# A change to a kernel

A Trainium2 kernel in raw Bass. Each change is traced through the code before it is run; then its result is given, and at the end why.

## The inputs

From the reference program:

~~~python
D_MODEL = 1024
BATCH = 1
SEQ = 1024
DEPTH = 2
DEC_BATCH = 8
DEC_SEQ = 8
PAST_LEN = 4096
PAGE_SIZE = 128
HEAD_DIM = 64
GMLP_HEADS = 8
GMLP_WIDTH = GMLP_HEADS * HEAD_DIM
CHUNK = 128
ATTN_HEADS = 8
KV_HEADS = 2
GQA_GROUP = ATTN_HEADS // KV_HEADS
ATTN_WIDTH = ATTN_HEADS * HEAD_DIM
KV_WIDTH = KV_HEADS * HEAD_DIM
WINDOW = 128
ROPE_THETA = 10000.0
MIX_WIDTH = GMLP_WIDTH + ATTN_WIDTH
IN_WIDTH = 2 * GMLP_WIDTH + ATTN_WIDTH + 2 * KV_WIDTH
D_FF = 2816
CONV_WIDTH = 3
LN_EPS = 1e-5
DEEPNORM_ALPHA = (2.0 * DEPTH) ** 0.25
DEEPNORM_BETA = (8.0 * DEPTH) ** -0.25
NEG_INF = -1e30
kernel_name = "hybrid_gmlp_swa_sink_convffn_deepnorm_step"
_drawn_inputs = setup_inputs
def setup_inputs(seed: int = 0) -> dict:
    key = jax.random.key(seed)
    ks = jax.random.split(key, 24)
    def nrm(k, shape, scale):
        return jax.random.normal(k, shape, jnp.float32) * scale
    return {
        "x_prompt": nrm(ks[0], (BATCH, SEQ, D_MODEL), 1.0),
        "x_sample": nrm(ks[1], (DEC_BATCH, DEC_SEQ, D_MODEL), 1.0),
        "cache_swa_k": nrm(ks[2], (DEPTH, DEC_BATCH, WINDOW, KV_HEADS, HEAD_DIM), 1.0),
        "cache_swa_v": nrm(ks[3], (DEPTH, DEC_BATCH, WINDOW, KV_HEADS, HEAD_DIM), 1.0),
        "cache_conv": nrm(ks[4], (DEPTH, DEC_BATCH, CONV_WIDTH - 1, 2 * D_FF), 1.0),
        "w_in": nrm(ks[5], (DEPTH, D_MODEL, IN_WIDTH), D_MODEL ** -0.5),
        "gmlp_ln_g": 1.0 + nrm(ks[6], (DEPTH, GMLP_HEADS, HEAD_DIM), 0.02),
        "gmlp_ln_b": nrm(ks[7], (DEPTH, GMLP_HEADS, HEAD_DIM), 0.02),
        "w_spatial": nrm(ks[8], (DEPTH, GMLP_HEADS, CHUNK, CHUNK), 0.5 * CHUNK ** -0.5),
        "b_spatial": 1.0 + nrm(ks[9], (DEPTH, GMLP_HEADS, CHUNK), 0.02),
        "attn_sinks": nrm(ks[10], (DEPTH, ATTN_HEADS), 0.5),
        "w_out": nrm(ks[11], (DEPTH, MIX_WIDTH, D_MODEL), MIX_WIDTH ** -0.5 * DEEPNORM_BETA),
        "ln1_g": 1.0 + nrm(ks[12], (DEPTH, D_MODEL), 0.02),
        "ln1_b": nrm(ks[13], (DEPTH, D_MODEL), 0.02),
        "w_up": nrm(ks[14], (DEPTH, D_MODEL, 2 * D_FF), D_MODEL ** -0.5),
        "conv_w": nrm(ks[15], (DEPTH, CONV_WIDTH, 2 * D_FF), CONV_WIDTH ** -0.5),
        "conv_b": nrm(ks[16], (DEPTH, 2 * D_FF), 0.02),
        "w_down": nrm(ks[17], (DEPTH, D_FF, D_MODEL), D_FF ** -0.5 * DEEPNORM_BETA),
        "ln2_g": 1.0 + nrm(ks[18], (DEPTH, D_MODEL), 0.02),
        "ln2_b": nrm(ks[19], (DEPTH, D_MODEL), 0.02),
    }
def setup_inputs(seed=0):
    import zlib
    import numpy as np
    out = dict(_drawn_inputs(seed))
    spreads = {}
    factors = {'gmlp_ln_g': 2.733,
     'gmlp_ln_b': 2.867,
     'b_spatial': 8.0,
     'attn_sinks': 8.0,
     'conv_b': 6.132}
    for name, (base, spread) in spreads.items():
        noise = np.random.default_rng([zlib.crc32(name.encode()), seed]).standard_normal(out[name].shape)
        drawn = base * np.exp(spread * noise) if base else spread * noise
        out[name] = __import__('jax').numpy.asarray(drawn.astype(out[name].dtype))
    for name, factor in factors.items():
        out[name] = (out[name] * factor).astype(out[name].dtype)
    return out
~~~

## The kernel

This version passes the check below. Parts that the changes do not touch are left out, as marked.

~~~python
from contextlib import ExitStack
import numpy as np
import concourse.bass as bass
from concourse import mybir
F32 = mybir.dt.float32
F32R = mybir.dt.float32r
ACT = mybir.ActivationFunctionType
ALU = mybir.AluOpType
AX = mybir.AxisListType
P = 128
D, SEQ, DEPTH, DB, DS = 1024, 1024, 2, 8, 8
HD, HEADS, KV, WINDOW, PAST = 64, 8, 2, 128, 4096
DFF = 2816
NS = DB * DS
T = SEQ + NS
KD = D // P
HK = KD // 2
NB = SEQ // P
HT = SEQ // 2
HS = NS // 2
HW_ = HT + HS
CH = [(0, 384), (384, 768), (768, T)]
INT = 14
NZ = 10
# ... lines 25 to 27 left out
T_ZV, T_K, T_V, T_ZU, T_Q = 0, 4, 5, 6, 10
# ... lines 29 to 31 left out
SCALE = HD ** -0.5
# ... lines 33 to 42 left out
OUTU = len(G3) * KD
# ... lines 44 to 58 left out
        at = 1 if b == 0 else GM_V * (b - 1) + 5
    elif step == GM_V:
        at = GM_V * (b + 1) + (0 if last else 1)
    elif step <= 4 or last:
        at = GM_V * b + step
    else:
        at = GM_V * b + step + 1
# ... lines 66 to 100 left out
M_OPS = [(4, 8, 0, 3), (0, 4, 0, 3), (0, 8, 3, 4), (0, 8, 4, 5), (0, 8, 5, 8), (0, 8, 8, 9)]
M_AT = {0: (16, 0), 1: (16, P), 2: (16, 2 * P), 3: (0, 0), 4: (16, 3 * P), 5: (0, P), 6: (0, 2 * P), 7: (0, 3 * P), 8: (16, 0)}
X_TURN = (4, 6, 8)
def trunk(nc, x_prompt, x_sample, cache_k, cache_v, cache_conv, w_in, gmlp_g, gmlp_b, w_spatial,
# ... lines 105 to 108 left out
    with ctx:
        base = 16512
        cursor = [base]
        def at(name, shape, off, dt=F32):
            return nc.alloc_sbuf_tensor_at(name, shape, dt, offset=off)
# ... lines 114 to 125 left out
        ident = new("ident", [P, P])
        mask_off = cursor[0]
        mask = new("mask", [P, 3, 2 * P])
# ... lines 129 to 153 left out
        assert h_off + INT * T * 4 <= end, (h_off + INT * T * 4, end)
# ... lines 155 to 169 left out
        hT = at("hT", [P, INT, T], h_off)
# ... lines 171 to 174 left out
        zst = at("zst", [P, 4, P], f_off + 10240)
        cb = at("cb", [P, HEADS * HD], f_off + 12288)
        sq = at("sq", [P, HEADS * HD], f_off + 14336)
        BD = at("BD", [NS, HEADS, NS], f_off + 16384)
# ... lines 179 to 189 stand in the diff
        wsraw = at("wsraw", [P, HEADS, P], h_off + 13 * 4352)
        Sb = at("Sb", [P, HEADS, 2 * P], f_off)
        pTb = at("pTb", [P, 2, HEADS, P], f_off + 8192)
        kvs = at("kvs", [NS, 2 * P], a_off + 12800)
        ktok = at("ktok", [P, P], a_off + 8704)
# ... lines 195 to 200 left out
        vnew = at("vnew", [DS, DB, P], a_off + 4352)
        mix = hT[:, MIX:MIX + KD, :]
# ... lines 203 to 220 left out
        z_scr = nc.dram_tensor("z_scr", [T, D], F32, kind="Internal").ap()
        y_scr = nc.dram_tensor("y_scr", [T, D], F32, kind="Internal").ap()
        a_scr = nc.dram_tensor("a_scr", [FT, P, CV], F32, kind="Internal").ap()
        ps = ctx.enter_context(nc.psum_tensor("ps", [P, 8, 512], F32))
# ... lines 225 to 231 stand in the diff
                  "wu_landed0 wu_landed1 u_hi u_lop u_lov u_sum u_p snap_g up_mv up_in "
                  "u_u2 u_c11 u_u3 u_v u_c22 u_c21 u_c12 tap_g tap_u cv_g1 cv_g cv_u1 cv_u gelu prod a_out0 a_out1 "
                  "rows_pe rows_ev rows_out wd_landed0 wd_landed1 wd_landed2 wd_landed3 ar_landed0 ar_landed1 ar_landed2 ar_landed3 "
                  "d_hi d_lo a_hi a_lo d_used d_done gain_landed xp1 xp ln_y1 ln_y y_out0 y_out1 y_out2").split():
            S[n] = ctx.enter_context(nc.semaphore(n))
        def after(eng, name, count):
            if count > 0:
                eng.wait_ge(S[name], count)
# ... lines 240 to 254 left out
        def rows_of(t):
            return slice(P * t, P * t + tokens(t))
# ... lines 257 to 262 left out
        def m_part(op, low):
            k0, k1, t0, t1 = M_OPS[op]
            q = 8 * low
            row, col = M_AT[t0]
            return mrow[:, row + q + k0:row + q + k1, col:col + tokens(t0) * (t1 - t0)]
# ... lines 268 to 270 left out
        def block_of(f, b):
            s0 = (2 + 2 * f) % 4
            which, k0 = {B_11: (0, 0), B_12: (0, HK), B_S2: (0, 0), B_S1: (1, 0), B_22: (1, HK), B_S3: (1, HK), B_S4: (0, HK)}[b]
            return wblk[s0 + which][:, k0:k0 + HK, :]
# ... lines 275 to 281 left out
        def first_cols(t):
            return slice(max(HS, P * (t - HK)), P * (t - HK) + P)
# ... lines 284 to 288 left out
        def wc_count(l, c):
# ... lines 290 to 292 left out
            mine = [m for m in range(OUTU) if (m + 2) % 4 == slot]
# ... lines 294 to 298 left out
        def _(sp):
            sp.dma_start(ident[:], c_ident).then_inc(S["id_landed"], 16)
# ... lines 301 to 326 left out
            def up_cols(l, f):
                s0 = (2 + 2 * f) % 4
                if f == 0:
                    sp.wait_ge(S["w_lo"], l * WIO + INT + OUTU - 2)
                elif f == 1:
                    sp.wait_ge(S["w_lo"], l * WIO + INT + OUTU)
# ... lines 333 to 355 left out
            def x_rows(l, t):
                i, n = slot_of(0, t), CORD.index(t)
                if l == 0:
                    src = x_prompt[0, rows_of(t), :] if t < NB else x_sample.rearrange("b t d -> (b t) d")
                else:
                    sp.wait_ge(S[f"y_out{t % 3}"], 16 * (l * 3 - 3 + t // 3 + 1))
                    src = y_scr[rows_of(t), :]
# ... lines 363 to 368 left out
            def z_rows(l, t):
                i = slot_of(0, t)
                sp.wait_ge(S["ln_z"], c_n(l, t) + 1)
                sp.dma_start(z_scr[rows_of(t), :], rzc[i][0:tokens(t), :]).then_inc(S[f"z_out{i}"], 16)
            def z_back(l, t):
# ... lines 374 to 379 left out
                sp.dma_start(rzd[t % 3][0:tokens(t), :], z_scr[rows_of(t), :]).then_inc(S[f"rz_landed{t % 3}"], 16)
# ... lines 381 to 386 left out
            def y_rows(l, t):
                sp.wait_ge(S["ln_y"], l * NTOK + t + 1)
                if l < DEPTH - 1:
                    dst = y_scr[rows_of(t), :]
                else:
                    dst = y_prompt[0, rows_of(t), :] if t < NB else y_sample.rearrange("b t d -> (b t) d")
# ... lines 393 to 404 left out
            for b in range(NB + 1):
                if b >= XS:
                    sp.wait_ge(S["x_tr"], b - XS + 1)
                src = x_prompt[0, rows_of(b), :] if b < NB else x_sample.rearrange("b t d -> (b t) d")
# ... lines 409 to 411 left out
            def body(l):
# ... lines 413 to 418 left out
                for dst, src in ((mask[:], c_mask), (smask[:], c_smask), (selS[0:HEADS, :], c_sel)):
# ... lines 420 to 441 left out
                sp.dma_start(cosT[:], c_cos).then_inc(S["cs_landed"], 16)
                sp.dma_start(sinT[:], c_sin).then_inc(S["cs_landed"], 16)
# ... lines 444 to 447 left out
                sp.wait_ge(S["in_ev"], l * NZ + 5)
                for qd in range(4):
                    o = 32 * (qd ^ 1)
                    sp.dma_start(swk[32 * qd:32 * qd + 32, :], hT[o:o + 32, T_K, :]).then_inc(S["k_sw"], 16)
                pair_in(l, 5)
                sp.wait_ge(S["g_dve"], gm_at(l * (NB + 1), NB, 9))
                sp.dma_start(o_gv[l].rearrange("b t h d -> (b t) (h d)"), cb[0:NS, :]).then_inc(S["gv_out"], 16)
# ... lines 455 to 461 stand in the diff
                                     hT[o:o + 32, T_Q:T_Q + 4, rows_of(b)]).then_inc(S[f"q_sw{b % 2}"], 16)
                sp.wait_ge(S["in_ev"], l * NZ + 10)
                for b in range(2):
                    swap_q(b)
# ... lines 466 to 478 left out
                sp.wait_ge(S["gv_out"], 16 * (l + 1))
# ... lines 480 to 484 left out
                sp.dma_start(o_vp[l, 0].rearrange("s k d -> s (k d)"), vring[:, (NB - 1) % 2, :]).then_inc(S["kv_out"], 16)
# ... lines 486 to 498 left out
                for g in range(3):
                    for kk in range(KD):
                        c = KD * (g + 1) + kk
                        if c < OUTU:
                            out_row(l, c)
                        elif c < OUTU + 2:
                            up_cols(l, c - OUTU)
# ... lines 506 to 546 left out
            sp.wait_ge(S["gv_out"], 16 * DEPTH)
# ... lines 548 to 552 left out
        def _(pool):
            pool.memset(zero2[:], 0.0)
            pool.memset(epsT[:], EPS).then_inc(S["pad_ok"], 1)
            def lo_in(l, j):
                slot = j % 4
                pool.wait_ge(S["w_hi"], l * WIO + j + 1)
                pool.tensor_tensor(wl[j % 2][:], wraw[slot // 2][:, :, 128 * (slot % 2):128 * (slot % 2) + 128],
                                   wh[j % 2][:].bitcast(F32), ALU.subtract).then_inc(S["w_lo"], 1)
            def lo_out(l, c):
                pool.wait_ge(S["w_hi"], l * WIO + INT + c + 1)
                if c >= 2:
# ... lines 564 to 569 stand in the diff
            def sum_up(l, f, b):
                n = 4 * (l * FT + f)
                a11, a12, a21, a22 = (block_of(f, q) for q in (B_11, B_12, B_S1, B_22))
                if b == B_S1:
                    pool.wait_ge(S[f"wu_landed{f % 2}"], 32 * (l * (FT // 2) + f // 2 + 1))
                    pool.tensor_tensor(a21, a21, a22, ALU.add).then_inc(S["u_sum"], 1)
# ... lines 576 to 586 left out
            def residual(l, t):
# ... lines 588 to 590 left out
                pool.tensor_tensor(rz, rz, gain[0][0:tokens(t), :], ALU.mult).then_inc(S["xp1"], 1)
                pool.wait_ge(S["xp1"], l * NTOK + t + 1)
                pool.tensor_tensor(rz, rz, gain[1][0:tokens(t), :], ALU.add).then_inc(S["xp"], 1)
            def body(l):
                for j in range(2, 4):
                    lo_in(l, j)
                if l:
                    pool.wait_ge(S["d_done"], l * NTOK)
                pool.wait_ge(S["par_tr"], l + 1)
                pool.memset(BD[:], 0.0).then_inc(S["bd_zero"], 1)
                lo_in(l, 4)
                pool.wait_ge(S["wt_ev"], l + 1)
# ... lines 603 to 611 stand in the diff
                for b in (B_S1, B_S2, B_S4):
                    sum_up(l, 0, b)
                for b in (B_S2, B_S1, B_22):
                    lo_up(l, 0, b)
# ... lines 616 to 626 left out
                if l < DEPTH - 1:
                    lo_in(l + 1, 0)
                    lo_in(l + 1, 1)
            lo_in(0, 0)
            lo_in(0, 1)
# ... lines 632 to 634 left out
        def _(act):
            def hi_in(l, j):
# ... lines 637 to 641 left out
                if j >= 2:
                    act.wait_ge(S["in_done"], l * 3 * INT + (5 if j == 2 else 3 * (j - 1)))
# ... lines 644 to 647 left out
            def hi_out(l, c):
                act.wait_ge(S[f"wc_landed{(c + 2) % 4}"], wc_count(l, c))
                if c < 2:
                    act.wait_ge(S["in_done"], l * 3 * INT + 39 + 3 * c)
                else:
                    act.wait_ge(S["w_lo"], l * WIO + INT + c - 1)
# ... lines 654 to 656 left out
            def x_hi(l, t):
                act.wait_ge(S["x_tr"], l * NTOK + t + 1)
                src = x_bank(l, t).rearrange("p b (k t) -> p b k t", t=P)[:, :, :, 0:tokens(t)]
                act.activation(xh[:, :, rows_of(t)].rearrange("p (b k) t -> p b k t", b=2), src, ACT.Copy).then_inc(S["x_hi"], 1)
            def m_hi(l, op):
                k0, k1, t0, t1 = M_OPS[op]
                if op == 0:
                    act.wait_ge(S["in_done"], (l + 1) * 3 * INT)
# ... lines 665 to 674 left out
                act.activation(m_part(op, 0), mix[:, k0:k1, P * t0:P * t0 + tokens(t0) * (t1 - t0)], ACT.Copy).then_inc(S["m_hi"], 1)
# ... lines 676 to 684 left out
            def turned(l, t):
                act.wait_ge(S["z_tr"], c_n(l, t) + 1)
                for k in range(HK):
                    e = act.activation(mix[:, k, rows_of(t)], ps[:, 6, P * k:P * k + tokens(t)],
                                       ACT.Identity, scale=lnp[:, k:k + 1], bias=lnp[:, 8 + k:9 + k])
                e.then_inc(S["xf_ev"], 1)
            def operand_hi(l, t, part):
# ... lines 692 to 700 left out
                if t < HK:
                    act.activation(ba[:, 0:8, HS + P * t:HS + P * t + P], mix[:, :, rows_of(t)], ACT.Copy).then_inc(S["xo_hi"], 1)
                elif t < NB and part < 2:
                    cols, q = first_cols(t), 8 * part
                    act.wait_ge(S["t_sum"], ts_n(l, t, 1 + 2 * part))
                    act.activation(bt[:, 4 + q:12 + q, cols], btf[:, 24 + q:32 + q, cols], ACT.Copy).then_inc(S["xo_hi"], 1)
                elif t < NB:
                    act.activation(bt[:, 0:4, P * (t - HK):P * (t - HK) + P], mix[:, HK:KD, rows_of(t)], ACT.Copy).then_inc(S["xo_hi"], 1)
                elif part == 0:
                    act.activation(ba[:, 0:8, 0:HS], mix[:, :, SEQ:SEQ + HS], ACT.Copy).then_inc(S["xo_hi"], 1)
                elif part == 1:
                    act.wait_ge(S["t_sum"], ts_n(l, t, 7))
                    for cols in (slice(0, HS), slice(HT, HW_)):
                        e = act.activation(bt[:, 4:20, cols], btf[:, 24:40, cols], ACT.Copy)
# ... lines 715 to 745 left out
            def moves(l, f):
# ... lines 747 to 757 left out
                act.activation(x[:, :, C0:HS], zero2[:].unsqueeze(1).to_broadcast([P, 2, 2]), ACT.Copy).then_inc(S["up_in"], 1)
# ... lines 759 to 797 left out
            def body(l):
                def evac_in(p, c):
# ... lines 800 to 805 left out
                    act.wait_ge(S["in_done"], l * 3 * INT + (2 * c + p + 1 if p < 2 else 3 * p + c + 1))
                    e = act.activation(hT[:, t, a:b], ps[:, 3 * (p % 2) + c, 0:b - a], ACT.Gelu if t < 4 else ACT.Copy)
                    if c == 2:
                        e.then_inc(S["in_ev"], 1)
# ... lines 810 to 824 left out
                for b in range(NB + 1):
                    q = tokens(b)
                    n = l * (NB + 1) + b
                    act.wait_ge(S["g_dve"], gm_at(l * (NB + 1), b, 4))
                    act.activation(sq[0:q, :], cb[0:q, :], ACT.Square).then_inc(S["g_act"], 1)
                    act.wait_ge(S["g_dve"], gm_at(l * (NB + 1), b, 5))
                    act.activation(gst[0:q, 2, :], gst[0:q, 1, :], ACT.Sqrt, bias=epsT[0:q, 0:1], scale=1.0 / HD)\
                        .then_inc(S["g_act"], 1)
                    for u in (2 * b, 2 * b + 1):
                        evac_in(4 + u // 3, u % 3)
                def zu_evac(u):
                    z, (a, b) = u // 3, CH[u % 3]
                    act.wait_ge(S["in_done"], l * 3 * INT + 30 + u + 1)
                    act.activation(hT[:, T_ZU + z, a:b], ps[:, u % 2, 0:b - a], ACT.Copy).then_inc(S["zu_ev"], 1)
# ... lines 839 to 849 left out
                act.wait_ge(S["gv_out"], 16 * (l + 1))
# ... lines 851 to 854 left out
                for b in range(NB):
                    n = l * NB + b
                    for hf in range(2):
                        if hf and b:
                            o_evac(b - 1)
                        act.wait_ge(S["a_neg"], 2 * n + hf + 1)
# ... lines 861 to 863 left out
                        act.activation(ast[:, 4, 4 * hf:4 * hf + 4], ast[:, 2, 4 * hf:4 * hf + 4], ACT.Exp).then_inc(S["a_exp"], 1)
# ... lines 865 to 983 left out
        def _(dve):
# ... lines 985 to 989 left out
            def m_lo(l, op):
                k0, k1, t0, t1 = M_OPS[op]
# ... lines 992 to 994 left out
            def summed(l, which, t):
# ... lines 996 to 1003 left out
                dve.scalar_tensor_tensor(out=rz[0:q, :].rearrange("p (b n) -> p b n", n=512), in0=rz[0:q, :].rearrange("p (b n) -> p b n", n=512),
                                         scalar=ALPHA, in1=ps[0:q, 2 * i:2 * i + 2, :], op0=ALU.mult, op1=ALU.add).then_inc(S["ln_r"], 1)
# ... lines 1006 to 1011 left out
            def scaled(l, which, t):
# ... lines 1013 to 1015 left out
                if which == 0:
                    dve.wait_ge(S["ln_rs"], n + 1)
                    dve.scalar_tensor_tensor(out=nmr[0:q, i, :], in0=mv[0:q, i, 0:1], scalar=-1.0, in1=rst[0:q, i, :],
                                             op0=ALU.mult, op1=ALU.mult).then_inc(S["ln_nm"], 1)
# ... lines 1020 to 1034 left out
            def sum_third(l, t):
                cols = first_cols(t)
                right = slice(HT + cols.start, HT + cols.stop)
                dve.tensor_tensor(btf[:, 32:36, cols], mix[:, HK:KD, right], mix[:, 0:HK, right], ALU.subtract).then_inc(S["t_sum"], 1)
            def operand_sums(l, t):
                if t < NB:
                    cols = first_cols(t)
# ... lines 1042 to 1059 left out
            def operand_lo(l, t, part):
                dve.wait_ge(S["xo_hi"], xo_n(l, t, part))
                if t < HK:
                    cols = slice(HS + P * t, HS + P * t + P)
                    dst, src, hi = ba[:, 8:16, cols], mix[:, :, rows_of(t)], ba[:, 0:8, cols]
                elif t < NB and part < 2:
                    cols, q = first_cols(t), 8 * part
                    dst, src, hi = bt[:, 24 + q:32 + q, cols], btf[:, 24 + q:32 + q, cols], bt[:, 4 + q:12 + q, cols]
                elif t < NB:
                    cols = slice(P * (t - HK), P * (t - HK) + P)
# ... lines 1070 to 1072 left out
                elif part == 1:
                    cols = slice(HT, HW_)
                    dve.tensor_tensor(bt[:, 24:40, cols], btf[:, 24:40, cols], bt[:, 4:20, cols].bitcast(F32), ALU.subtract)
                    cols = slice(0, HS)
# ... lines 1077 to 1098 left out
            def joined(l, f, out):
# ... lines 1100 to 1104 left out
                if out == "c11":
                    dve.wait_ge(S["snap_g"], n + 1)
                    dve.tensor_tensor(g1, first(f), done(B_12), ALU.add).then_inc(S["u_c11"], 1)
                elif out == "u2":
                    dve.tensor_tensor(u1, first(f), done(B_S2), ALU.add).then_inc(S["u_u2"], 1)
                elif out == "v":
                    dve.wait_ge(S["u_u2"], n + 1)
                    dve.tensor_tensor(g2, u1, done(B_S1), ALU.add).then_inc(S["u_v"], 1)
                elif out == "u3":
                    dve.wait_ge(S["u_v"], n + 1)
                    dve.tensor_tensor(u1, u1, done(B_S3), ALU.add).then_inc(S["u_u3"], 1)
                elif out == "c22":
                    dve.wait_ge(S["u_v"], n + 1)
                    dve.tensor_tensor(u2, g2, done(B_S3), ALU.add).then_inc(S["u_c22"], 1)
                elif out == "c21":
                    dve.wait_ge(S["u_u3"], n + 1)
                    dve.tensor_tensor(u1, u1, done(B_22), ALU.add).then_inc(S["u_c21"], 1)
                else:
                    dve.wait_ge(S["u_c22"], n + 1)
                    dve.tensor_tensor(g2, g2, done(B_S4), ALU.add).then_inc(S["u_c12"], 1)
# ... lines 1125 to 1140 left out
            def product(l, f):
# ... lines 1142 to 1144 left out
                dve.tensor_tensor(hg[f % 2][:], hg[f % 2][:], hu[:], ALU.mult).then_inc(S["prod"], 1)
            def rows_evac(l, f):
                dve.wait_ge(S["rows_pe"], l * FT + f + 1)
                if f % 2 == 0:
                    after(dve, "rows_out", 96 * (l * (FT // 2) + f // 2))
# ... lines 1150 to 1168 left out
            def body(l):
# ... lines 1170 to 1178 left out
                dve.tensor_scalar(nsinkp[:], ps[:, 6, 480:481], -1.0, None, ALU.mult)
                dve.tensor_scalar(nsink[:], sinkb[:], -1.0, None, ALU.mult).then_inc(S["par_ev"], 1)
                dve.wait_ge(S["wt_tr"], l + 1)
                dve.tensor_copy(Wt[:], ps[:, 6:8, :].rearrange("p b (h t) -> p (b h) t", t=P)).then_inc(S["wt_ev"], 1)
                dve.wait_ge(S["in_ev"], l * NZ + 4)
                gd = S["g_dve"]
                def heads(x):
                    return x.rearrange("p (h d) -> p h d", d=HD)
                def gm(b, step):
                    q = tokens(b)
                    n = l * (NB + 1) + b
                    blk = hT[:, T_ZV:T_ZV + 4, b * P:b * P + q]
                    tok = cb[0:q, :]
                    pz = heads(ps[0:q, 6, :])
                    def behind(st):
                        dve.wait_ge(S["g_dve"], gm_at(l * (NB + 1), b, st))
                    def bc(x):
                        return x.unsqueeze(2).to_broadcast([q, HEADS, HD])
                    if step == 1:
                        e = dve.tensor_copy(zst[:, :, 0:q], blk)
                    elif step == 2:
                        dve.wait_ge(S["g_pe"], 2 * n + 1)
                        e = dve.tensor_reduce(out=gst[0:q, 0, :], in_=pz, op=ALU.add, axis=AX.X)
                    elif step == 3:
                        behind(2)
                        e = dve.tensor_scalar(gst[0:q, 0, :], gst[0:q, 0, :], -1.0 / HD, None, ALU.mult)
                    elif step == 4:
                        behind(3)
                        e = dve.tensor_tensor(heads(tok), pz, bc(gst[0:q, 0, :]), ALU.add)
                    elif step == 5:
                        dve.wait_ge(S["g_act"], 2 * n + 1)
                        e = dve.tensor_reduce(out=gst[0:q, 1, :], in_=heads(sq[0:q, :]), op=ALU.add, axis=AX.X)
                    elif step == 6:
                        dve.wait_ge(S["g_act"], 2 * n + 2)
                        e = dve.reciprocal(gst[0:q, 2, :], gst[0:q, 2, :])
                    elif step == 7:
                        behind(6)
                        e = dve.tensor_tensor(heads(tok), heads(tok), bc(gst[0:q, 2, :]), ALU.mult)
                    elif step == 8:
                        behind(7)
                        e = dve.tensor_tensor(tok, tok, gB[0:q, :], ALU.mult)
                    elif step == 9:
                        behind(8)
                        e = dve.tensor_tensor(tok, tok, bB[0:q, :], ALU.add)
                    else:
                        dve.wait_ge(S["g_pe"], 2 * n + 2)
                        if b < NB:
                            e = dve.tensor_tensor(blk, ps[:, 7, :].rearrange("p (j t) -> p j t", t=P), bT[:], ALU.add)
                        else:
                            for j in range(4):
                                f_ = ps[:, 7, 0:4 * NS].rearrange("p (j b t) -> p j b t", b=DB, t=DS)[:, j]
                                b_ = bT[:, j, 0:DS].unsqueeze(1).to_broadcast([P, DB, DS])
                                e = dve.tensor_tensor(blk[:, j, :].rearrange("p (b t) -> p b t", t=DS), f_, b_, ALU.add)
# ... lines 1232 to 1243 left out
                dve.wait_ge(S["k_sw"], 64 * (l + 1))
                dve.wait_ge(S["cs_landed"], 32 * (l + 1))
                kT = hT[:, T_K, :]
                dve.tensor_tensor(kT, kT, cosT[:], ALU.mult).then_inc(S["k_rot"], 1)
                dve.tensor_tensor(swk[:], swk[:], sinT[:], ALU.mult).then_inc(S["k_rot"], 1)
# ... lines 1249 to 1277 stand in the diff
                    dve.wait_ge(S["a_max"], k + 1)
                    dve.scalar_tensor_tensor(out=ast[:, 1, hs], in0=ast[:, 0, hs], scalar=-1.0, in1=nsink[:, hs],
                                             op0=ALU.mult, op1=ALU.min).then_inc(S["a_m"], 1)
                    dve.wait_ge(S["a_m"], k + 1)
                    dve.tensor_tensor(ast[:, 2, hs], ast[:, 1, hs], sinkb[:, hs], ALU.add).then_inc(S["a_neg"], 1)
                def softmax_out(b, hf):
                    k, hs = 2 * (l * NB + b) + hf, slice(4 * hf, 4 * hf + 4)
                    dve.wait_ge(S["a_exp"], k + 1)
                    dve.tensor_tensor(ast[:, 5, hs], ast[:, 3, hs], ast[:, 4, hs], ALU.add).then_inc(S["a_den"], 1)
                    dve.wait_ge(S["a_den"], k + 1)
                    dve.reciprocal(ast[:, 5, hs], ast[:, 5, hs]).then_inc(S["a_rd"], 1)
                    dve.wait_ge(S["a_rd"], k + 1)
                    dve.tensor_tensor(Sb[:, hs, :], Sb[:, hs, :], ast[:, 5, hs].unsqueeze(2).to_broadcast([P, 4, 2 * P]), ALU.mult)\
                        .then_inc(S["a_nrm"], 1)
                def gate(pair):
                    dve.wait_ge(S["zu_gelu"], 2 * l + pair + 1)
# ... lines 1294 to 1300 stand in the diff
                    softmax_in(b, 1)
# ... lines 1302 to 1309 stand in the diff
                    softmax_out(b, 1)
                m_lo(l, 0)
                dve.wait_ge(S["kv_tr"], l + 1)
                dve.tensor_copy(ktok[:], ps[:, 7, P:2 * P]).then_inc(S["kv_ev"], 1)
                m_lo(l, 1)
                sd = S["s_dve"]
                qs = qr[0][:, 0:2, :].rearrange("p a c -> p (a c)").rearrange("p (b j t) -> p j b t", j=4, t=DS)
# ... lines 1317 to 1321 left out
                dve.tensor_copy(kcT[:, :, P:P + DS], hT[:, T_K, SEQ:T].rearrange("p (b t) -> p b t", t=DS)).then_inc(sd, 1)
                dve.wait_ge(S["q_sw0"], (l * 5 + 5) * 64)
                for j in range(4):
                    q_in = hT[:, T_Q + j, SEQ:T].rearrange("p (b t) -> p b t", t=DS)
                    e = dve.tensor_tensor(qs[:, j], q_in, cosT[:, SEQ:T].rearrange("p (b t) -> p b t", t=DS), ALU.mult)
                e.then_inc(sd, 1)
                dve.tensor_tensor(swq[0][:, :, 0:NS], swq[0][:, :, 0:NS], sinT[:, SEQ:T].unsqueeze(1).to_broadcast([P, 4, NS]), ALU.mult)\
                    .then_inc(sd, 1)
                s_after(3)
                dve.tensor_tensor(qs, qs, seqs(swq[0][:, :, 0:NS]), ALU.add).then_inc(sd, 1)
# ... lines 1332 to 1345 left out
                dve.scalar_tensor_tensor(out=Ss[:], in0=src, scalar=SCALE, in1=smask[:].unsqueeze(1).to_broadcast([P, 4, P + DS]),
                                         op0=ALU.mult, op1=ALU.add).then_inc(sd, 1)
# ... lines 1348 to 1350 left out
                dve.scalar_tensor_tensor(out=sst[:, 1, :], in0=sst[:, 0, :], scalar=-1.0, in1=nsinkp[:].to_broadcast([P, 4]),
                                         op0=ALU.mult, op1=ALU.min).then_inc(sd, 1)
                s_after(12)
                dve.tensor_tensor(sst[:, 2, :], sst[:, 1, :], sinkp[:].to_broadcast([P, 4]), ALU.add).then_inc(sd, 1)
                dve.wait_ge(S["s_act"], 2 * l + 1)
                dve.tensor_tensor(sst[:, 5, :], sst[:, 3, :], sst[:, 4, :], ALU.add).then_inc(sd, 1)
# ... lines 1357 to 1359 left out
                dve.tensor_tensor(Ss[:], Ss[:], sst[:, 5, :].unsqueeze(2).to_broadcast([P, 4, P + DS]), ALU.mult).then_inc(sd, 1)
# ... lines 1361 to 1446 left out
        def _(pe):
# ... lines 1448 to 1454 left out
            def turn_x(l, t):
# ... lines 1456 to 1467 left out
                for k in range(KD):
                    e = pe.transpose(bank[:, k // 4, P * (k % 4):P * (k % 4) + q], src[0:q, P * k:P * k + P], ident[0:q, 0:q])
                e.then_inc(S["x_tr"], 1)
            def turn_z(l, t):
                n, q = c_n(l, t), tokens(t)
                pe.wait_ge(S["ln_z"], n + 1)
                after(pe, "xf_ev", n)
                after(pe, "xf_dv", n)
                for k in range(KD):
                    e = pe.transpose(ps[:, 6 + k // 4, P * (k % 4):P * (k % 4) + q], rzc[slot_of(0, t)][0:q, P * k:P * k + P], ident[0:q, 0:q])
# ... lines 1478 to 1486 left out
            def body(l):
# ... lines 1488 to 1509 left out
                def in_chunk(p, c):
                    if c == 0:
                        pe.wait_ge(S["w_lo"], l * WIO + p + 1)
                        if p >= 2:
                            pe.wait_ge(S["in_ev"], l * NZ + p - 1)
# ... lines 1515 to 1529 left out
                for f in range(UPT):
                    e = pe.transpose(ps[:, 6 + f // 22, 20 * (f % 22):20 * (f % 22) + 20], rows[0:20, P * f:P * f + P], ident[0:20, 0:20])
                pe.transpose(ps[:, 6, 440:472], lnraw[0:32, :], ident[0:32, 0:32])
# ... lines 1533 to 1537 left out
                for h in range(HEADS):
                    e = pe.transpose(ps[:, 6 + h // 4, P * (h % 4):P * (h % 4) + P], wsraw[:, h, :], ident[:])
                e.then_inc(S["wt_tr"], 1)
                for b in range(NB + 1):
# ... lines 1542 to 1544 left out
                    pe.wait_ge(S["g_dve"], gm_at(l * (NB + 1), b, 1))
                    for j in range(4):
                        e = pe.transpose(ps[0:q, 6, P * j:P * j + P], zst[:, j, 0:q], ident[:])
                    e.then_inc(S["g_pe"], 1)
# ... lines 1549 to 1554 left out
                    pe.wait_ge(S["g_dve"], gm_at(l * (NB + 1), b, 9))
# ... lines 1556 to 1560 left out
                    e.then_inc(S["g_pe"], 1)
                def zu(u):
                    if u % 3 == 0:
                        pe.wait_ge(S["w_lo"], l * WIO + 10 + u // 3 + 1)
                    if u < 2:
                        pe.wait_ge(S["in_ev"], l * NZ + 9)
                    else:
                        pe.wait_ge(S["zu_ev"], l * 12 + u - 1)
# ... lines 1569 to 1587 stand in the diff
                        k = 4 * (l * NB + b) + 2 * hf + sl
                        after(pe, "a_ptev", k - 1 if b or hf else 4 * l * NB)
                        for i in range(4):
                            e = pe.transpose(ps[:, 4 + sl, P * i:P * i + P], Sb[:, 4 * hf + i, P * sl:P * sl + P], ident[:])
                        e.then_inc(S["pe_tr"], 1)
                def values(b):
                    n = l * NB + b
                    pe.wait_ge(S["a_ptev"], 4 * n + 4)
                    pe.wait_ge(S["a_vr"], n + 1)
                    after(pe, "a_oev", n)
# ... lines 1598 to 1608 stand in the diff
                for b in range(NB):
                    for u in range(ZAT[b], ZAT[b + 1]):
                        zu(u)
                    if b < NB - 1:
                        values_in(b + 1)
                        scores(b + 1, 0)
                    turned(b, 0)
                    turned(b, 1)
# ... lines 1617 to 1623 stand in the diff
                    pe.wait_ge(S["a_oev"], (l + 1) * NB)
                    pe.transpose(ps[0:NS, 6, 0:P], hT[:, T_K, SEQ:T], ident[:])
                    pe.transpose(ps[0:NS, 6, P:2 * P], hT[:, T_V, SEQ:T], ident[:])
                    for b in range(4):
                        e = pe.transpose(ps[0:DS, 7, P * b:P * b + P], hT[:, T_V, SEQ + DS * b:SEQ + DS * b + DS], ident[:])
                    e.then_inc(sp_, 1)
                def samp_turn2():
                    pe.wait_ge(S["kvc_landed"], 32 * (l + 1))
                    pe.wait_ge(S["s_dve"], 18 * l + 6)
                    for b in range(4, DB):
                        pe.transpose(ps[0:DS, 6, P * (b - 4):P * (b - 4) + P], hT[:, T_V, SEQ + DS * b:SEQ + DS * b + DS], ident[:])
                    for b in range(4):
                        e = pe.transpose(ps[:, 7, P * b:P * b + P], kraw[:, b, :], ident[:])
                    e.then_inc(sp_, 1)
                def samp_keys():
                    pe.wait_ge(S["s_dve"], 18 * l + 7)
                    for b in range(4, DB):
                        e = pe.transpose(ps[:, 6, P * (b - 4):P * (b - 4) + P], kraw[:, b, :], ident[:])
                    e.then_inc(sp_, 1)
                def samp_scores():
                    pe.wait_ge(S["s_dve"], 18 * l + 9)
                    for g in range(4):
                        for u in range(4):
                            b, kv = 2 * g + u // 2, u % 2
                            o = 64 * kv
                            e = nc.tensor.matmul(ps[32 * u:32 * u + 32, 6 + g // 2, 256 * (g % 2):256 * (g % 2) + P + DS],
                                                 qr[0][o:o + 64, b // 4, 32 * (b % 4):32 * (b % 4) + 32], kcT[o:o + 64, b, :], start=True, stop=True)
                    e.then_inc(sp_, 1)
                def samp_turned():
                    pe.wait_ge(S["s_dve"], 18 * l + 16)
                    for g in range(4):
                        pe.transpose(ps[:, 6, P * g:P * g + P], Ss[:, g, 0:P], ident[:])
                        e = pe.transpose(ps[0:DS, 7, P * g:P * g + P], Ss[:, g, P:P + DS], ident[:])
# ... lines 1657 to 1668 left out
                def out_hi(c):
                    pe.wait_ge(S["w_hi"], l * WIO + INT + c + 1)
                    return rh[c % 2]
                def out_lo(c):
                    pe.wait_ge(S["w_lo"], l * WIO + INT + c + 1)
# ... lines 1674 to 1681 left out
                pe.wait_ge(S["a_sm"], 2 * NB * (l + 1))
# ... lines 1683 to 1805 left out
def constants():
# ... lines 1807 to 1811 left out
    cosT = np.concatenate([cos] * 4, axis=0).astype(np.float32)
    sinT = np.concatenate([-sin, sin] * 2, axis=0).astype(np.float32)
# ... lines 1814 to 1817 left out
    mask = np.stack([np.concatenate([cur, prev], 1), np.concatenate([prev, cur], 1), np.concatenate([cur, none], 1)],
# ... lines 1819 to 1821 left out
    ident = np.eye(P, dtype=np.float32)
# ... lines 1823 to 1847 left out
~~~

## The check

Each version is built for the chip and then run in the instruction-level simulator with its race detector on. The run must end, and the outputs must be finite and agree with the reference within bounds. A version can fail by a data race, a semaphore race, a deadlock, NaN or inf, wrong values, a read of memory that it has not written, or a refusal by the build. The simulator fills memory that was never written with NaN and refuses most reads of bytes that still belong to an earlier tile.

## Change 1, to the kernel above

~~~diff
--- before.py
+++ after.py
@@ -179,11 +179,9 @@
         a_off = f_off + 18432
         cosT = at("cosT", [P, T], a_off)
         sinT = at("sinT", [P, T], a_off + 4352)
-        kring = at("kring", [P, 2, P], a_off + 8704)
         vring = at("vring", [P, 2, P], a_off + 9728)
         qr = [at(f"qr{i}", [P, 4, P], a_off + 10752 + 2048 * i) for i in range(2)]
         swq = [at(f"swq{i}", [P, 4, P], a_off + 14848 + 2048 * i) for i in range(2)]
-        vst = at("vst", [P, P], a_off + 18944)
         swk = at("swk", [P, T], a_off + 8704)
         rows = at("rows", [32, UPT * P], f_off + 14336)
         xin = [at(f"xin{i}", [P, D], f_off + 4096 * i) for i in range(XS)]
@@ -225,7 +223,7 @@
         S = {}
         for n in ("id_landed const_landed x_landed0 x_landed1 x_landed2 x_landed3 x_tr x_hi x_lo par_landed cs_landed bd_landed bd_zero par_tr "
                   "par_ev wt_tr wt_ev wt_ok wa_landed0 wa_landed1 w_hi w_lo in_done in_ev zu_ev zu_gelu gated "
-                  "g_dve g_pe g_act gv_out k_sw k_rot q_sw0 q_sw1 a_pre a_sm a_max a_m a_neg a_vr a_exp a_den a_rd a_nrm "
+                  "g_dve g_pe g_act gv_out k_sw k_rot q_sw0 q_sw1 q_rot a_sm a_max a_m a_neg a_vr a_exp a_den a_rd a_nrm "
                   "a_ptev a_oev pe_vtr pe_s pe_tr pe_pv kv_tr kv_ev kv_out kvc_landed s_pe s_dve s_act s_out c_out pad_ok "
                   "m_hi m_lo wc_landed0 wc_landed1 wc_landed2 wc_landed3 c_hused c_used c_done rz_landed0 rz_landed1 rz_landed2 "
                   "ln_r ln_bn ln_ag ln_sd ln_rs ln_nm ln_z z_tr xf_ev xf_dv z_out0 z_out1 z_out2 t_sum xo_hi xo_lo "
@@ -455,7 +453,7 @@
                 pair_in(l, 6)
                 def swap_q(b):
                     if b >= 2:
-                        sp.wait_ge(S["a_pre"], (l * NB + b - 2) * 5 + 5)
+                        sp.wait_ge(S["q_rot"], 3 * (l * NB + b - 2) + 3)
                     for qd in range(4):
                         o = 32 * (qd ^ 1)
                         sp.dma_start(swq[b % 2][32 * qd:32 * qd + 32, :, 0:tokens(b)],
@@ -564,6 +562,21 @@
                     name, count = used_c(l, c - 2)
                     pool.wait_ge(S[name], count)
                 pool.tensor_tensor(rl[c % 2][:], wrow[(c + 2) % 4][:], rh[c % 2][:].bitcast(F32), ALU.subtract).then_inc(S["w_lo"], 1)
+            def rotate(l, b):
+                n, p = l * NB + b, b % 2
+                cols = slice(b * P, b * P + P)
+                if b == 0:
+                    pool.wait_ge(S["in_ev"], l * NZ + 10)
+                    pool.wait_ge(S["cs_landed"], 32 * (l + 1))
+                    pool.wait_ge(S["k_rot"], 3 * (l + 1))
+                if b >= 2:
+                    pool.wait_ge(S["pe_s"], 2 * (n - 2) + 2)
+                pool.tensor_tensor(qr[p][:], hT[:, T_Q:T_Q + 4, cols], cosT[:, cols].unsqueeze(1).to_broadcast([P, 4, P]), ALU.mult)\
+                    .then_inc(S["q_rot"], 1)
+                pool.wait_ge(S[f"q_sw{p}"], (l * (5 - p) + b // 2 + 1) * 64)
+                pool.tensor_tensor(swq[p][:], swq[p][:], sinT[:, cols].unsqueeze(1).to_broadcast([P, 4, P]), ALU.mult).then_inc(S["q_rot"], 1)
+                pool.wait_ge(S["q_rot"], 3 * n + 2)
+                pool.tensor_tensor(qr[p][:], qr[p][:], swq[p][:], ALU.add).then_inc(S["q_rot"], 1)
             def lo_up(l, f, b):
                 pool.wait_ge(S["u_hi"], 7 * (l * FT + f) + SPLIT.index(b) + 1)
                 pool.tensor_tensor(bl[b][:], block_of(f, b), bh[b][:].bitcast(F32), ALU.subtract).then_inc(S["u_lop"], 1)
@@ -603,9 +616,19 @@
                 pool.wait_ge(S["bd_zero"], l + 1)
                 pool.affine_select(out=Wt[:], in_=Wt[:], compare_op=ALU.is_ge, fill=0.0, base=0,
                                    pattern=[[0, HEADS], [1, P]], channel_multiplier=-1).then_inc(S["wt_ok"], 1)
-                for j in range(5, INT):
+                for j in range(5, INT - 2):
                     lo_in(l, j)
-                for c in range(OUTU):
+                for b in range(3):
+                    rotate(l, b)
+                lo_in(l, INT - 2)
+                for b in range(3, 5):
+                    rotate(l, b)
+                lo_in(l, INT - 1)
+                for b in range(5, 7):
+                    rotate(l, b)
+                lo_out(l, 0)
+                rotate(l, NB - 1)
+                for c in range(1, OUTU):
                     lo_out(l, c)
                 lo_up(l, 0, B_11)
                 lo_up(l, 0, B_12)
@@ -1249,29 +1272,14 @@
                 dve.wait_ge(S["k_rot"], 3 * l + 2)
                 dve.tensor_tensor(kT, kT, swk[:], ALU.add).then_inc(S["k_rot"], 1)
                 dve.wait_ge(S["k_rot"], 3 * l + 3)
-                dve.memset(kring[:, 1, :], 0.0)
                 dve.memset(vring[:, 1, :], 0.0)
-                def pre(b):
-                    n, p = l * NB + b, b % 2
-                    cols = slice(b * P, b * P + P)
-                    ap_ = S["a_pre"]
-                    after(dve, "pe_s", 2 * n)
-                    dve.tensor_copy(kring[:, p, :], hT[:, T_K, cols]).then_inc(ap_, 1)
-                    after(dve, "pe_vtr", n)
-                    dve.tensor_copy(vst[:], hT[:, T_V, cols]).then_inc(ap_, 1)
-                    dve.tensor_tensor(qr[p][:], hT[:, T_Q:T_Q + 4, cols], cosT[:, cols].unsqueeze(1).to_broadcast([P, 4, P]), ALU.mult)\
-                        .then_inc(ap_, 1)
-                    dve.wait_ge(S[f"q_sw{p}"], (l * (5 - p) + b // 2 + 1) * 64)
-                    dve.tensor_tensor(swq[p][:], swq[p][:], sinT[:, cols].unsqueeze(1).to_broadcast([P, 4, P]), ALU.mult).then_inc(ap_, 1)
-                    dve.wait_ge(S["a_pre"], 5 * n + 4)
-                    dve.tensor_tensor(qr[p][:], qr[p][:], swq[p][:], ALU.add).then_inc(ap_, 1)
                 def softmax_in(b, hf):
                     n, hs = l * NB + b, slice(4 * hf, 4 * hf + 4)
                     k = 2 * n + hf
                     dve.wait_ge(S["pe_s"], k + 1)
                     after(dve, "pe_tr", 2 * k - 2 if b else 4 * n)
                     dve.scalar_tensor_tensor(out=Sb[:, hs, :], in0=ps[:, 2:4, :].rearrange("p b (h k) -> p (b h) k", k=2 * P),
-                                             scalar=SCALE, in1=mask[:, b % 2 if b else 2, :].unsqueeze(1).to_broadcast([P, 4, 2 * P]),
+                                             scalar=SCALE, in1=mask[:, 1 if b else 2, :].unsqueeze(1).to_broadcast([P, 4, 2 * P]),
                                              op0=ALU.mult, op1=ALU.add).then_inc(S["a_sm"], 1)
                     dve.wait_ge(S["a_sm"], k + 1)
                     dve.tensor_reduce(out=ast[:, 0, hs], in_=Sb[:, hs, :], op=ALU.max, axis=AX.X).then_inc(S["a_max"], 1)
@@ -1294,7 +1302,6 @@
                     dve.wait_ge(S["g_dve"], (l + 1) * (NB + 1) * GM_V)
                     zu = hT[:, T_ZU + 2 * pair:T_ZU + 2 * pair + 2, :]
                     dve.tensor_tensor(zu, zu, hT[:, T_ZV + 2 * pair:T_ZV + 2 * pair + 2, :], ALU.mult).then_inc(S["gated"], 1)
-                pre(0)
                 for b in range(NB):
                     n = l * NB + b
                     softmax_in(b, 0)
@@ -1302,8 +1309,6 @@
                     dve.wait_ge(S["pe_vtr"], n + 1)
                     after(dve, "pe_pv", n)
                     dve.tensor_copy(vring[:, b % 2, :], ps[:, 7, 0:P]).then_inc(S["a_vr"], 1)
-                    if b < NB - 1:
-                        pre(b + 1)
                     if b in (3, 7):
                         gate(b // 4)
                     softmax_out(b, 0)
@@ -1569,19 +1574,19 @@
                     chunk(u // 3, u % 3, u % 2)
                 def scores(b, hf):
                     n = l * NB + b
-                    pe.wait_ge(S["a_pre"], 5 * n + 5)
+                    pe.wait_ge(S["q_rot"], 3 * n + 3)
+                    k0 = P * max(b - 1, 0)
                     after(pe, "a_sm", 2 * n + hf)
                     for j in range(2 * hf, 2 * hf + 2):
                         for kv in range(KV):
                             o = 64 * kv
                             e = nc.tensor.matmul(ps[:, 2 + kv, 256 * (j % 2):256 * (j % 2) + 2 * P], qr[b % 2][o:o + 64, j, :],
-                                                 kring[o:o + 64, :, :], start=True, stop=True)
+                                                 hT[o:o + 64, T_K, k0:k0 + 2 * P], start=True, stop=True)
                     e.then_inc(S["pe_s"], 1)
                 def values_in(b):
                     n = l * NB + b
-                    pe.wait_ge(S["a_pre"], 5 * n + 2)
                     after(pe, "a_vr", n)
-                    pe.transpose(ps[:, 7, 0:P], vst[:], ident[:]).then_inc(S["pe_vtr"], 1)
+                    pe.transpose(ps[:, 7, 0:P], hT[:, T_V, rows_of(b)], ident[:]).then_inc(S["pe_vtr"], 1)
                 def turned(b, hf):
                     pe.wait_ge(S["a_nrm"], 2 * (l * NB + b) + hf + 1)
                     for sl in range(2):
@@ -1598,11 +1603,12 @@
                     for kv in range(KV):
                         o = 64 * kv
                         for sl in range(2):
-                            e = nc.tensor.matmul(ps[o:o + 64, 6, :], vring[:, sl, o:o + 64],
+                            e = nc.tensor.matmul(ps[o:o + 64, 6, :], vring[:, (b - 1 + sl) % 2 if b else sl, o:o + 64],
                                                  pTb[:, sl, 4 * kv:4 * kv + 4, :], start=(sl == 0), stop=(sl == 1))
                     e.then_inc(S["pe_pv"], 1)
                 zu(0)
                 zu(1)
+                pe.wait_ge(S["k_rot"], 3 * (l + 1))
                 values_in(0)
                 scores(0, 0)
                 scores(0, 1)
@@ -1617,7 +1623,7 @@
                     if b < NB - 1:
                         scores(b + 1, 1)
                     values(b)
-                pe.transpose(ps[:, 7, P:2 * P], kring[:, (NB - 1) % 2, :], ident[:]).then_inc(S["kv_tr"], 1)
+                pe.transpose(ps[:, 7, P:2 * P], hT[:, T_K, rows_of(NB - 1)], ident[:]).then_inc(S["kv_tr"], 1)
                 sp_ = S["s_pe"]
                 def samp_turn():
                     pe.wait_ge(S["kv_ev"], l + 1)
~~~

### Trace

1. The diff, in order.
- Layout: `kring` (a_off+8704) and `vst` (a_off+18944) go. `vring`, `qr`, `swq` and `swk` keep their offsets.
- Semaphores: `a_pre` (5 per block, DVE) becomes `q_rot` (3 per block, Pool).
- SP: `swap_q(b)` waits on `q_rot`.
- Pool: new `rotate(l, b)`, threaded among `lo_in` 12, 13 and `lo_out` 0.
- DVE: `pre` and the memset of kring go; the mask index is 1, or 2 for block 0.
- PE: scores read `hT[.., T_K, k0:k0+256]`, `values_in` transposes hT's V, `values` picks the vring slot by parity, one `k_rot` wait is added, and `kv_tr` reads hT's K.

2. Do mask and key order match? The constants stack `[cur, prev]`, `[prev, cur]`, `[cur, none]`. Block 0: k0=0, keys are blocks 0 and 1, mask 2 keeps the first half. The second half is now real K of block 1 rather than zeros, finite, and takes the mask's "none" half. Block 1: k0=0, keys 0 and 1, mask 1 = prev, cur. Block 7: k0=768, columns 768..1023, blocks 6 and 7. No access reaches the sample columns. The order is right on each trip.

3. Do the values follow that order? The copy stores V of block b in `vring[:, b % 2]`. For b=0, sl 0 takes slot 0 (V0) and sl 1 takes slot 1, which the remaining memset zeroes. For b=1, sl 0 takes (0)%2=0 = V0 and sl 1 takes slot 1 = V1. For b=4, sl 0 takes slot 1 = V3 and sl 1 takes slot 0 = V4. For b=7: slot 0 = V6, slot 1 = V7. The probabilities are transposed by halves `P*sl`, so the halves agree. Overwriting slot b%2 waits `after(dve, "pe_pv", n)`, meaning values(b-1) has finished with V(b-2).

4. Is K complete when PE first reads it? The last of the three `k_rot` increments comes after `tensor_tensor(kT, kT, swk[:], ALU.add)`. PE waits for `3 * (l + 1)` before `values_in(0)`: 3 in layer 0, 6 in layer 1. That is the full count, and only DVE is shown incrementing it.

5. Is V in hT complete? The removed wait `a_pre 5n+2` went with the vst copy. PE first runs zu(0) and zu(1), each with `wait_ge(S["in_ev"], l * NZ + 9)`. Nine passes have then been evacuated. K is covered at count 5, since SP reads it there; the mapping from pass to tile (800-805) is left out, but if passes follow T_V = 5 after T_K = 4, V is the sixth. A V placed tenth would escape this wait; the T_ constants and the ordering make that unlikely.

6. Was the removed wait also guarding PSUM? Bank 7 was last read by DVE in `gm`'s last step. The k_rot instructions stand after that loop in the DVE body, and the Trainium skill's PSUM page describes the VectorE queue as strict FIFO; the k_rot wait therefore follows those reads. Later trips use `after(pe, "a_vr", n)`, the count of copies out of bank 7 before block b. Banks 2 and 3 for scores(0,0): the ACT evacuations of passes 8 and 9 are covered by `in_ev l*NZ+10` on Pool, then q_rot. Later `a_sm 2n+hf` covers the previous half. Bank 6 is untouched by the change.

7. Pool's rotate, layer 0, b=0: waits in_ev 10, cs_landed 32, k_rot 3. The swk bytes are 8704..13056, overlapping qr0 (10752..12800) and 256 bytes of qr1. DVE's last read of swk is the add counted by k_rot 3, so both qr buffers are safe. The first product raises q_rot to 1, the second waits q_sw0 64 and raises it to 2, the add waits for 2 and raises it to 3. At b=1 the counts are 4, 5, 6, with q_sw1 64. At b=4, n=4: pe_s 6 (both halves of block 2), q_sw0 192, q_rot 13, 14, 15. At layer 1, b=7: n=15, pe_s 28, q_sw1 (4+3+1)*64=512, q_rot 46..48. Each wait equals what was issued. Partitions match between the Pool instructions, so the GPSIMD warning about one core reading another core's partitions does not bite, and the add waits anyway. All operands are SBUF float32 with broadcast steps on free dimensions, legal for Pool.

8. swq reuse: the SP DMA for b waits `3*(l*NB+b-2)+3`; for b=2 that is 3, after the add that reads swq0. For b=8 it is 21, after rotate(6). The sample part on DVE then waits `q_sw0 (l*5+5)*64`. DVE writes `qs` over qr0 after waiting kv_tr, which PE issues after all scores; ordered.

9. Does anything overwrite hT's K, V or Q during attention? Attention output goes to mix; the value of MIX and `o_evac` are left out. Should it land on Q columns of block b, then rotate(b) → scores(b) → values(b) → o_evac(b) orders it. K and V are still read by the sample turns afterwards, which the passing kernel relies on. The new kv_tr source is the same rotated K block 7. `ktok`, on the old kring bytes, meets no PE reader now.

10. Can the Pool order close a cycle? Pool: lo_in up to 11, rotate 0,1,2, lo_in 12, rotate 3,4, lo_in 13, rotate 5,6, lo_out 0, rotate 7. rotate(2) needs scores(0,*), which needs rotate(0) and DVE's softmax_in(0,0). rotate(3) needs scores(1,1) and lo_in(12). The latter needs hi_in(12), which waits in_done 3*11=33, so zu(2) must be finished. lo_in(13) needs in_done 36, zu(5); lo_out(0) needs in_done 39, zu(8). PE needs rotate(3) at iteration 2, rotate(5) at 4, rotate(7) at 6. `gate(0)` at b=3 needs the first pair of zu tiles, presumably zu 0..5, so zu(5) is issued by iteration 3, before rotate(5) is needed. zu(8) by iteration 6 fits an even spread of ten chunks over eight iterations.
 In reverse, zu(3) needs lo_in 11, placed before every rotate. zu(6) needs lo_in 12, behind rotate(2), which needs only block 0. zu(9) needs lo_in 13, behind rotate(4), which needs scores(2,1).
 ZAT, ACT's places for hi_in(12), hi_in(13), hi_out(0), and SP's order at 466-478 are left out. No cycle appears in the printed lines; this is the open risk.

11. Layer 1: are Pool's writes ordered after old users of the a_off area? Pool's k_rot 6 wait follows DVE at the same point where the old `pre(0)` stood, so Pool inherits what DVE had. cosT and sinT are reloaded under cs_landed 64, which Pool waits for.

12. Weighing. Masks, slots, counts and PSUM banks agree on every trip traced. The riskiest new access is PE's direct read of hT's K and V, closed by `pe.wait_ge(S["k_rot"], 3 * (l + 1))` and zu's in_ev wait. What could still break it is a deadlock from Pool's interleaving with unseen ACT or SP places, possible rather than shown. The forecast is that the version passes.

Verdict before the run: it passes the check (chance of passing: 80 in 100).

### Result

The version passed the check. It also gave the right result on a Trainium2 chip.

## Why change 1 passed

A near version failed with a data race:

~~~text
RaceCondition: Single-core race (core 0)
WRITE(qr0_120) without proper synchronization with prior op WRITE(swk_124) which is DVE instruction #111, but this WRITE is only synchronized with DVE instructions through #101.
Prior Instruction I-6818 : DVE TensorTensor out=[dt.float32@swk_124_set:[[1088, 128], [1, 1088]]] in=[dt.float32@swk_124_set:[[1088, 128], [1, 1088]], dt.float32@sinT_118_set:[[1088, 128], [1, 1088]]] op=AluOpType.mult  update:S[k_rot]++1
[cut]
~~~

From that version to this one:

~~~diff
--- before.py
+++ after.py
@@ -569,4 +569,5 @@
                     pool.wait_ge(S["in_ev"], l * NZ + 10)
                     pool.wait_ge(S["cs_landed"], 32 * (l + 1))
+                    pool.wait_ge(S["k_rot"], 3 * (l + 1))
                 if b >= 2:
                     pool.wait_ge(S["pe_s"], 2 * (n - 2) + 2)
@@ -1608,6 +1609,6 @@
                 zu(0)
                 zu(1)
+                pe.wait_ge(S["k_rot"], 3 * (l + 1))
                 values_in(0)
-                pe.wait_ge(S["k_rot"], 3 * (l + 1))
                 scores(0, 0)
                 scores(0, 1)
~~~

The easiest place to break was Pool's first write of a rotated query. `swk` starts at `a_off + 8704` and takes 1088 × 4 = 4352 bytes, so it ends at 13056. `qr0` occupies 10752 to 12800 and lies wholly inside it; `qr1` shares 256 bytes.

Formerly DVE wrote `qr` itself, after its own `dve.wait_ge(S["k_rot"], 3 * l + 3)`. Once the work moves to Pool, that wait protects nothing there. The near version's `rotate` at `b == 0` waited only on `in_ev` and `cs_landed`. Its message names exactly this pair: WRITE(qr0_120) against DVE #111, the `swk` multiply that increments `k_rot`, with synchronization only through #101.

The added `pool.wait_ge(S["k_rot"], 3 * (l + 1))` needs all three increments, and the third comes from the add that last reads `swk`. The overlap and the counts come from the code; the requirement of an ordering comes from the message.

The PE wait, moved ahead of `values_in(0)`, likely orders that transpose into bank 7 behind DVE's earlier `gm` reads, since the old `a_pre` wait is gone. That placement alone was not run.

Direct K reads hold because k0 and the mask index give prev, cur from block 1 on, and the `vring` index follows the same order.

The trace in hindsight. Step 7 decided it: it set the 8704 to 13056 span of `swk` over both `qr` buffers and closed it with k_rot 3, the pair in the near version's message. Step 12 ranked PE's direct read of K and V as riskiest instead, though its closing line is sound.



Step 5 rested on the unprinted pass-to-tile mapping, step 6 on the unprinted end of the `gm` loop, and step 10 on the unprinted `ZAT`, ACT and SP places. The pass and the separate chip result settle that no deadlock arose from Pool's interleaving in those runs, and that the outputs were right.

To carry over. When work moves from one engine to another, list the buffers that share bytes with its outputs and check that the new engine is itself ordered after the last reader or writer of each, because a wait on the old engine alone does not carry over.
